# A change to a kernel

A Trainium2 kernel in Tile for eight cores. Each change is traced through the code before it is run; then its result is given, and at the end why.

## The inputs

From the reference program:

~~~python
D_MODEL = 1024
BATCH = 1
SEQ = 256
DEPTH = 2
N_A = DEPTH // 2
N_B = DEPTH - N_A
N_DENSE = (DEPTH + 1) // 2
N_MOE = DEPTH // 2
MEM_LEN = 256
HEAD_DIM = 64
MEM_HEADS = 4
MEM_DIM = MEM_HEADS * HEAD_DIM
MIX_DIM = D_MODEL - MEM_DIM
GLA_HEADS = 4
GLA_DV = MIX_DIM // GLA_HEADS
GLA_DK = GLA_DV // 2
GLA_KDIM = GLA_HEADS * GLA_DK
GLA_GATE_RANK = 16
GLA_GATE_NORM = 16.0
GLA_CHUNK = 64
DIFF_HEADS = MIX_DIM // (2 * HEAD_DIM)
DIFF_VDIM = 2 * HEAD_DIM
Q_BLOCK = 128
ROPE_THETA = 10000.0
FFN_DENSE = 2816
N_EXPERTS = 8
TOP_K = 2
FFN_EXPERT = 3584
MOE_BLOCK = 256
EPS = 1e-6
A_SPLITS = (GLA_KDIM, 2 * GLA_KDIM, 2 * GLA_KDIM + MIX_DIM, 2 * GLA_KDIM + 2 * MIX_DIM,
            2 * GLA_KDIM + 2 * MIX_DIM + GLA_GATE_RANK)
W_IN_A = 2 * GLA_KDIM + 2 * MIX_DIM + GLA_GATE_RANK + MEM_DIM
W_IN_B = MIX_DIM + MEM_DIM
kernel_name = "yoco_gla_diffattn_moe_memory"
_drawn_inputs = setup_float32
def setup_float32(seed: int = 0) -> dict:
    key = jax.random.key(0)
    ks = list(jax.random.split(key, 32))
    it = iter(ks)
    def normal(shape, scale):
        return jax.random.normal(next(it), shape, jnp.float32) * scale
    def w(shape, fan_in):
        return normal(shape, fan_in ** -0.5)
    def gain(shape):
        return 1.0 + normal(shape, 0.02)
    return {
        "x": normal((BATCH, SEQ, D_MODEL), 1.0),
        "mem": normal((BATCH, MEM_LEN, D_MODEL), 1.0),
        "g_mix": gain((DEPTH, D_MODEL)),
        "g_ffn": gain((DEPTH, D_MODEL)),
        "w_mem_kv": w((DEPTH, D_MODEL, 2 * MEM_DIM), D_MODEL),
        "w_out": w((DEPTH, D_MODEL, D_MODEL), D_MODEL),
        "w_in_a": w((N_A, D_MODEL, W_IN_A), D_MODEL),
        "w_gk_up": w((N_A, GLA_GATE_RANK, GLA_KDIM), GLA_GATE_RANK),
        "b_gk": normal((N_A, GLA_KDIM), 0.01),
        "g_gla": gain((N_A, GLA_DV)),
        "g_kv": gain((D_MODEL,)),
        "w_kv": w((D_MODEL, 2 * MIX_DIM), D_MODEL),
        "w_in_b": w((N_B, D_MODEL, W_IN_B), D_MODEL),
        "lambda_q1": normal((N_B, HEAD_DIM), 0.1),
        "lambda_k1": normal((N_B, HEAD_DIM), 0.1),
        "lambda_q2": normal((N_B, HEAD_DIM), 0.1),
        "lambda_k2": normal((N_B, HEAD_DIM), 0.1),
        "g_subln": gain((N_B, DIFF_VDIM)),
        "w_dense_gate": w((N_DENSE, D_MODEL, FFN_DENSE), D_MODEL),
        "w_dense_up": w((N_DENSE, D_MODEL, FFN_DENSE), D_MODEL),
        "w_dense_down": w((N_DENSE, FFN_DENSE, D_MODEL), FFN_DENSE),
        "w_router": w((N_MOE, D_MODEL, N_EXPERTS), D_MODEL),
        "w_exp_gate": w((N_MOE, N_EXPERTS, D_MODEL, FFN_EXPERT), D_MODEL),
        "w_exp_up": w((N_MOE, N_EXPERTS, D_MODEL, FFN_EXPERT), D_MODEL),
        "w_exp_down": w((N_MOE, N_EXPERTS, FFN_EXPERT, D_MODEL), FFN_EXPERT),
        "g_final": gain((D_MODEL,)),
    }
def setup_float32(seed=0):
    import zlib
    import numpy as np
    out = dict(_drawn_inputs(seed))
    spreads = {}
    factors = {'b_gk': 8.0, 'g_kv': 3.203, 'g_subln': 2.723, 'g_final': 2.809}
    for name, (base, spread) in spreads.items():
        noise = np.random.default_rng([zlib.crc32(name.encode()), seed]).standard_normal(out[name].shape)
        drawn = base * np.exp(spread * noise) if base else spread * noise
        out[name] = __import__('jax').numpy.asarray(drawn.astype(out[name].dtype))
    for name, factor in factors.items():
        out[name] = (out[name] * factor).astype(out[name].dtype)
    return out
def setup_inputs():
    return {k: jnp.asarray(v).astype(jnp.bfloat16) for k, v in setup_float32(0).items()}
~~~

## The kernel

This version passes the check below. Parts that the changes do not touch are left out, as marked.

~~~python
import contextlib
import math
import numpy as np
import ml_dtypes
import concourse.bass as bass
from concourse import mybir
ALL = ("core_a", "core_b", "hbm")
BF = mybir.dt.bfloat16
F32 = mybir.dt.float32
F16 = mybir.dt.float16
I32 = mybir.dt.int32
ACT = mybir.ActivationFunctionType
OP = mybir.AluOpType
AX = mybir.AxisListType
ENG = mybir.EngineType
EPS = 1e-6
GROUPS = [list(range(8))]
LAMBDA_INIT = 0.8 - 0.6 * math.exp(-0.3)
BLOCKS = ((0, 96), (96, 80), (176, 80))
MAXCAP = 256
KS = range(8)
def input_shard_spec():
    return {
        "w_exp_gate": (None, ALL, None, None),
        "w_exp_up": (None, ALL, None, None),
        "w_exp_down": (None, ALL, None, None),
        "w_dense_gate": (None, None, ALL),
        "w_dense_up": (None, None, ALL),
        "w_dense_down": (None, ALL, None),
        "w_out": (None, None, ALL),
        "w_in_b": (None, None, ALL),
        "w_router": (None, ALL, None),
        "w_mem_kv": (None, None, ALL),
    }
# ... lines 35 to 68 left out
def kernel(tc, ins, outs):
    nc = tc.nc
    V, S, P, T, Y = nc.vector, nc.scalar, nc.gpsimd, nc.tensor, nc.sync
    pid = nc.partition_id()
    head = pid // 2
    half = pid % 2
    cf_np, ct_np, cb_np = _constants()
    ct_d = nc.inline_tensor(ct_np, name="cst_f16")
    cf_d = nc.inline_tensor(cf_np, name="cst_f32")
    cb_d = nc.inline_tensor(cb_np, name="cst_bf16")
    keep = contextlib.ExitStack()
    keep.enter_context(tc.manual_schedule(engines={ENG.SP, ENG.Activation, ENG.DVE, ENG.PE}))
    pc = keep.enter_context(tc.sbuf_pool(name="pc", bufs=1))
    pe = keep.enter_context(tc.sbuf_pool(name="pe", bufs=1))
    ps = keep.enter_context(tc.psum_pool(name="ps", bufs=8))
    early = contextlib.ExitStack()
    pw = early.enter_context(tc.sbuf_pool(name="pw", bufs=1))
    pt = early.enter_context(tc.sbuf_pool(name="pt", bufs=10))
    def psum(shape, dt=F32):
        return ps.tile(shape, dt, name="ps", tag="ps")
    def mm(out, lhsT, rhs, start=True, stop=True):
        return T.matmul(out, lhsT, rhs, start=start, stop=stop)
    tags = {}
    for t, names in {
        "A": "xpo mixA yR mixB", "B": "mem x1A x2A", "C": "junk0 memT yS wr",
        "E": "w_gq w_q1", "F": "w_v0 w_k1", "G": "w_g0 w_v1", "H": "wo0 wo1", "I": "xrT x2T",
    }.items():
        for n_ in names.split():
            tags[n_] = t
    def wt(name, shape, dt=BF):
        return pw.tile(shape, dt, name=name, tag=tags.get(name, name))
    def tmp(name, shape, dt=F32):
        return pt.tile(shape, dt, name=name, tag="t")
    queue = []
    def ld(out, in_, depth=0):
        i = Y.dma_start(out=out, in_=in_)
        if depth and len(queue) >= depth:
            tc.add_manual_dep(i.ins, queue[-depth], mybir.DependencyInfo(
                mybir.DependencyClass.Sync, mybir.DependencyReason.DATA))
        queue.append(i.ins.name)
    def preload(name):
        tc.keep_in_program_order(S.preload_act_table_set(name))
    preload("natural_log_exp_and_others")
    wm = pc.tile([128, 512], BF, name="wm")
    V.memset(wm[:], 1.0)
    w_dg = wt("w_dg", [128, 8, 352])
    w_du = wt("w_du", [128, 8, 352])
    w_dd = wt("w_dd", [128, 3, 1024])
    xin = ins["x"]
    xpo = wt("xpo", [128, 2, 1024])
    cb = pc.tile([128, 1216], BF, name="cb")
    cbv = cb_d[bass.ds(pid, 1), :, :].rearrange("o p f -> (o p) f")
    cf = wt("cf", [128, 16], F32)
    ct = wt("ct", [128, 512], F16)
    gst = wt("gst", [16, 128])
    gst2 = wt("gst2", [32, 128])
    wa = ins["w_in_a"][0].rearrange("(k p) n -> p k n", p=128)
    w_gq = wt("w_gq", [128, 8, 272])
# ... lines 127 to 129 left out
    mem = wt("mem", [128, 2, 1024])
    wml = wt("wml", [128, 2, 8, 64])
    w_q0 = wt("w_q0", [128, 8, 96])
    w_v0 = wt("w_v0", [128, 8, 192])
    ggla = wt("ggla", [128, 192])
    w_g0 = wt("w_g0", [128, 8, 192])
    wo0 = wt("wo0", [128, 4, 2, 128])
    wod = ins["w_out"]
    xres = wt("xres", [128, 2, 128])
    ld(cb[:, 0:128], cbv[:, 0:128])
    ld(xpo[:, 1, :], xin[0, bass.ds(half * 128, 128), :])
    ld(gst[0:16, :], ins["g_mix"].rearrange("l (k p) -> (l k) p", p=128))
    ld(xpo[:, 0, :], xin[0, 0:128, :])
    ld(mem[:], ins["mem"][0].rearrange("(b p) d -> p b d", p=128))
    ld(w_gq[:], wa[:, :, 2304:2576])
    ld(wml[:], ins["w_mem_kv"].rearrange("l (p k) n -> p l k n", k=8))
    ld(wgk[:], ins["w_gk_up"][0][:, bass.ds(head * 96, 96)])
    ld(bgk[:], ins["b_gk"][:, bass.ds(head * 96, 96)], 8)
    ld(cb[:, 128:512], cbv[:, 128:512], 8)
    ld(w_k0[:], wa[:, :, bass.ds(head * 96 + 384, 96)], 8)
    ld(w_q0[:], wa[:, :, bass.ds(head * 96, 96)], 7)
    ld(cf[:], cf_d[bass.ds(pid, 1), :, :].rearrange("o p f -> (o p) f"), 6)
    for k in (0, 4):
        ld(w_v0[:, k:k + 4, :], wa[:, k:k + 4, bass.ds(head * 192 + 768, 192)], 5)
    ld(ggla[:], ins["g_gla"][0].partition_broadcast(128), 4)
    for k in (0, 4):
        ld(w_g0[:, k:k + 4, :], wa[:, k:k + 4, bass.ds(head * 192 + 1536, 192)], 4)
    ld(gst2[0:16, :], ins["g_ffn"].rearrange("l (k p) -> (l k) p", p=128), 4)
    ld(gst2[16:24, :], ins["g_kv"].rearrange("(k p) -> k p", p=128), 4)
    ld(gst2[24:32, :], ins["g_final"].rearrange("(k p) -> k p", p=128), 4)
    ident, triu, ones, dmask = cb[:, 0:128], cb[:, 128:256], cb[:, 256:384], cb[:, 384:512]
    ld(wo0[:, :, 0, :], wod[0][0:768, :].rearrange("(h r) n -> r h n", r=192)[0:128], 4)
    ld(wo0[0:64, :, 1, :], wod[0][0:768, :].rearrange("(h r) n -> r h n", r=192)[128:192], 4)
    ld(wo0[64:128, :, 1, :], wod[0][768:1024, :].rearrange("(h r) n -> r h n", r=64), 4)
    ld(xres[:], xin[0][:, bass.ds(pid * 128, 128)].rearrange("(b p) d -> p b d", p=128), 4)
    lqk = wt("lqk", [128, 4, 64])
    for i, n in enumerate(["lambda_q1", "lambda_k1", "lambda_q2", "lambda_k2"]):
        ld(lqk[:, i, :], ins[n][0].partition_broadcast(128), 6)
    gsub = wt("gsub", [128, 128])
    ld(gsub[:], ins["g_subln"][0].partition_broadcast(128), 6)
    w_r = wt("w_r", [128, 8])
    ld(w_r[:], ins["w_router"][0], 6)
    gp = wt("gp", [128, 2, 8])
    ld(gp[:, 0, :], ins["g_mix"][1].rearrange("(p k) -> p k", k=8), 6)
    ld(gp[:, 1, :], ins["g_kv"].rearrange("(p k) -> p k", k=8), 6)
    for w_, d_ in ((w_dg, ins["w_dense_gate"]), (w_du, ins["w_dense_up"])):
        dv = d_[0].rearrange("(k p) n -> p k n", p=128)
        for k in (0, 4):
            ld(w_[:, k:k + 4, :], dv[:, k:k + 4, :], 4)
    def load_l1():
        ld(w_q1[:], ins["w_in_b"][0].rearrange("(p k) n -> p k n", k=8), 4)
        wkv = ins["w_kv"].rearrange("(p k) n -> p k n", k=8)
        for k in (0, 4):
            ld(w_k1[:, k:k + 4, :], wkv[:, k:k + 4, bass.ds(pid * 128, 128)], 4)
        for k in (0, 4):
            ld(w_v1[:, k:k + 4, :], wkv[:, k:k + 4, bass.ds((pid * 128 + 768) % 1536, 128)], 4)
        for i in range(2):
            ld(w_dd[:, i, :], ins["w_dense_down"][0][128 * i:128 * i + 128, :], 4)
        ld(w_dd[0:96, 2, :], ins["w_dense_down"][0][256:352, :], 4)
        ld(ct[:], ct_d[bass.ds(pid, 1), :, :].rearrange("o p f -> (o p) f"), 4)
        ld(cb[:, 512:1216], cbv[:, 512:1216], 4)
        for i in range(2):
            ld_gu(weg[i], egd, i)
            ld_gu(weu[i], eud, i)
# ... lines 194 to 196 left out
    weg_t = pe.tile([128, 7, 8, 512], BF, name="weg")
    weg = [weg_t[:, i] for i in range(7)]
    weu = [pe.tile([128, 8, 512], BF, name="weu%d" % i) for i in range(4)]
    def ld_gu(t, d, i):
        for k in range(0, 8, 2):
            ld(t[:, k:k + 2, :], d[:, k:k + 2, 512 * i:512 * i + 512], 4)
    eps = pc.tile([128, 1], F32, name="eps")
    V.memset(eps[:], EPS)
    id16 = pc.tile([128, 128], F16, name="id16")
# ... lines 206 to 208 left out
    identf = wt("identf", [128, 128], F32)
    P.tensor_copy(identf[:], ident)
    def warm(n):
        w_ps = psum([128, 512])
        for _ in range(n):
            mm(w_ps[:], wm[:, 0:128], wm[:])
    warm(7)
    gT = pc.tile([128, 48], F32, name="gT")
    def gains(src, a, b):
        g_ps = psum([128, b - a], BF)
        T.transpose(g_ps[:], src[:], cb[0:b - a, 0:b - a])
        V.tensor_copy(gT[:, a:b], g_ps[:])
    gains(gst, 0, 16)
    n_rs = [0]
    def rstd_of(out, ss, n, scale=None):
        n_rs[0] += 1
        t = pc.tile(list(out.shape), F32, name="rs_tmp%d" % n_rs[0])
        S.activation(t[:], ss, ACT.Ln, bias=eps[0:out.shape[0], :], scale=1.0 / n if scale is None else scale)
        S.activation(out, t[:], ACT.Exp, scale=-0.5)
    def bcast_rows(rs, name, m=128):
        dg = tmp(name + "d", [128, 2, 128], F16)
        for b in range(2):
            V.tensor_scalar(dg[:, b, :], id16[:], rs[:, b:b + 1], None, OP.mult)
        o_ps = psum([m, 256])
        mm(o_ps[:], ones[:, 0:m], dg[:].rearrange("p b f -> p (b f)"))
        o = tmp(name, [m, 256])
        S.copy(o[:], o_ps[:])
        return o
    ss0 = wt("ss0", [128, 2], F32)
    junk0 = wt("junk0", [128, 1024])
    junk = wt("junk", [128, 192])
    hgT = wt("hgT", [128, 8, 256], F16)
    r0 = wt("r0", [128, 2], F32)
    S.activation(junk0[:], xpo[:, 1, :], ACT.Square, accum_out=ss0[:, 1:2])
    S.activation(junk0[:], xpo[:, 0, :], ACT.Square, accum_out=ss0[:, 0:1])
    rstd_of(r0[:], ss0[:], 1024)
    tps = {}
    for b in (1, 0):
        tp = tps[b] = psum([128, 8, 128], BF)
        for k in KS:
            T.transpose(tp[:, k, :], xpo[:, b, 128 * k:128 * k + 128], ident)
    def hg(b):
        for k0 in (0, 4):
            V.tensor_tensor(hgT[:, k0:k0 + 4, 128 * b:128 * b + 128], tps[b][:, k0:k0 + 4, :],
                            gT[:, k0:k0 + 4].unsqueeze(2).broadcast_to([128, 4, 128]), OP.mult)
# ... lines 254 to 258 left out
    memT = wt("memT", [128, 8, 256], F16)
# ... lines 260 to 288 left out
    kvb = wt("kvb", [128, 256], F16)
# ... lines 290 to 295 left out
    qT_ps = psum([96, 128])
    for k in KS:
        mm(qT_ps[:], w_q0[:, k, :], hgT[:, k, 128:256], k == 0, k == 7)
    def exchange(pairs):
        with tc.collective(replica_groups=GROUPS, shared_outs=[p[1] for p in pairs], sems=len(pairs)) as cc:
            incs = []
            for sem, (kind, dst, src, pat) in zip(cc.sems, pairs):
                incs.append(cc.remote_dma_broadcast_einops(dst, src, remote_sem=sem, **{kind: pat},
                                                           **({"sizes": {"k": 8}} if pat is REMAP else {})))
            for sem, inc, (kind, dst, src, pat) in zip(cc.sems, incs, pairs):
                cc.wait_inc(sem, inc, acquire=[dst])
    GATHER = "R p f -> S p R f"
    REMAP = "R (a k) f -> S (R a) k f"
    kvm = wt("kvm", [128, 8, 256], F16)
    exchange([("repeat", kvm[:], kvb[:], GATHER)])
    QS = 96 ** -0.5
    rfac = wt("rfac", [128, 4], F32)
    rown = r0[:, 1:2]
    V.tensor_scalar(rfac[:, 0:1], rown, -1.0, None, OP.mult)
    V.tensor_scalar(rfac[:, 1:2], rown, 0.125, None, OP.mult)
    V.tensor_scalar(rfac[:, 2:3], rown, rown, QS * QS / 192.0, OP.mult, OP.mult)
    V.tensor_scalar(rfac[:, 3:4], rown, rown, QS, OP.mult, OP.mult)
    gg = wt("gg", [128, 192], F32)
    P.tensor_scalar(gg[:], ggla[:], rfac[:, 3:4], None, OP.mult)
    rp = wt("rp", [128, 1], F32)
    P.tensor_tensor(rp[:], r0[:, 0:1], cf[:, 0:1], OP.mult)
    gk = tmp("gk", [96, 256])
    V.scalar_tensor_tensor(gk[:], z_ps[:], 0.0, zl[:], OP.min, OP.subtract)
    B = tmp("B", [96, 256])
    for b in (1, 0):
        V.tensor_tensor_scan(B[:, 128 * b:128 * b + 128], onesf[0:96, :], gk[:, 128 * b:128 * b + 128], 0.0, OP.mult, OP.add)
    I16 = 1.0 / 16.0
    Bo = B[:, 128:256]
    Bc = tmp("Bc", [96, 128])
    V.tensor_tensor(Bc[:].rearrange("p (c t) -> p c t", c=2), Bo.rearrange("p (c t) -> p c t", c=2),
                    B[:, 159:224:64].unsqueeze(2).broadcast_to([96, 2, 64]), OP.subtract)
    pb = wt("pb", [96, 1], F32)
    V.tensor_scalar(pb[:], B[:, 127:128], I16, None, OP.mult)
# ... lines 334 to 396 left out
    V.reduce_max(mx[:], sm_ps[:], AX.X)
    V.tensor_scalar(mx[:], mx[:], rfac[:, 1:2], -1.0, OP.mult, OP.mult)
    sg = tmp("sg", [128, 192])
    V.tensor_tensor(sg[:], g_ps[:], eg[:], OP.mult)
    pm = wt("pm", [128, 256], F16)
    sme = wt("sme", [128, 1], F32)
    S.activation(pm[:], sm_ps[:], ACT.Exp, bias=mx[:], scale=rfac[:, 1:2], accum_out=sme[:])
    so = wt("so", [128, 1], F32)
    S.activation(junk[:, 0:192], o_ps[:], ACT.Square, accum_out=so[:])
    ro = wt("ro", [128, 1], F32)
    rstd_of(ro[:], so[:], 192, rfac[:, 2:3])
    pmT_ps = psum([128, 2, 128], F16)
    for b in range(2):
        T.transpose(pmT_ps[:, b, :], pm[:, 128 * b:128 * b + 128], id16[:])
    V.tensor_tensor(sg[:], sg[:], gg[:], OP.mult)
    vm = wt("vm", [128, 2, 64], F16)
    V.tensor_copy(vm[:], vm_ps[:])
    pmT = wt("pmT", [128, 2, 128], F16)
    V.tensor_copy(pmT[:], pmT_ps[:])
    V.reciprocal(sme[:], sme[:])
    mo_ps = psum([128, 64])
    for b in range(2):
        mm(mo_ps[:], pmT[:, b, :], vm[:, b, :], b == 0, b == 1)
    mix = wt("mix", [128, 256], F16)
    V.scalar_tensor_tensor(mix[:, 0:192], o_ps[:], ro[:], sg[:], OP.mult, OP.mult)
    V.tensor_scalar(mix[:, 192:256], mo_ps[:], sme[:], None, OP.mult)
    mixT_ps = psum([128, 2, 128], F16)
    for b in (0, 1):
        T.transpose(mixT_ps[:, b, :], mix[:, 128 * b:128 * b + 128], id16[:])
    mixT = wt("mixT", [128, 2, 128], F16)
    V.tensor_copy(mixT[:], mixT_ps[:])
    mixA = wt("mixA", [128, 8, 256], F16)
    exchange([("repeat", mixA[:], mixT[:].rearrange("p b f -> p (b f)"), GATHER)])
    w_q1 = wt("w_q1", [128, 8, 128])
    w_k1 = wt("w_k1", [128, 8, 128])
    w_v1 = wt("w_v1", [128, 8, 128])
    load_l1()
    isd, ism = cf[:, 1:2], cf[:, 2:3]
    gains(gst2, 16, 48)
    gown = wt("gown", [128, 6], F32)
# ... lines 437 to 449 left out
    x1p = x1_ps[:].rearrange("p a t -> p (a t)")
    def sumsq_part(x_ps, name):
        sq = wt("sq_" + name, [128, 256])
        S.activation(sq[:], x_ps, ACT.Square)
        s_ps = psum([128, 2])
        for b in range(2):
            mm(s_ps[:, b:b + 1], sq[:, 128 * b:128 * b + 128], ones[:, 0:1])
        s_ = wt("ssp_" + name, [128, 2], F32)
        S.copy(s_[:], s_ps[:])
        return s_
    x1g = wt("x1g", [128, 256], F16)
    V.tensor_scalar(x1g[:], x1p, gown[:, 2:3], None, OP.mult)
    ssp1 = sumsq_part(x1p, "x1")
    x1T = wt("x1T", [128, 256], F32)
    V.tensor_copy(x1T[:], x1p)
    x1A = wt("x1A", [128, 8, 256], F16)
    ssA1 = wt("ssA1", [128, 8, 2], F32)
    exchange([("repeat", x1A[:], x1g[:], GATHER), ("repeat", ssA1[:], ssp1[:], GATHER)])
    gsc = wt("gsc", [128, 2, 8])
    V.tensor_copy(gsc[:, 0, :], gp[:, 0, :])
    V.tensor_scalar(gsc[:, 1, :], gp[:, 1, :], isd, None, OP.mult)
    w_qh = wt("w_qh", [128, 8, 128], F16)
    w_kh = wt("w_kh", [128, 8, 128], F16)
    w_vh = wt("w_vh", [128, 8, 128], F16)
    for src, dst, i in ((w_q1, w_qh, 0), (w_k1, w_kh, 1), (w_v1, w_vh, 1)):
        V.tensor_tensor(dst[:], src[:], gsc[:, i, :].unsqueeze(2).broadcast_to([128, 8, 128]), OP.mult)
    warm(12)
    def rstd_gathered(ssA, name):
        s_ = wt("ssum_" + name, [128, 2], F32)
        V.tensor_reduce(s_[:], ssA[:].rearrange("p r b -> p b r"), AX.X, OP.add)
        r_ = wt("rs_" + name, [128, 2], F32)
        rstd_of(r_[:], s_[:], 1024)
        return r_
    rs1 = rstd_gathered(ssA1, "x1")
    M = (128, 128, 96)
    hd = wt("hd", [128, 3, 256], F16)
    Gp, Up, gs, es, sr = {}, {}, {}, {}, {}
    for i, m in enumerate(M):
        Gp[i] = psum([128, 256])
        for k in KS:
            if i == 1 and k == 4:
                rb1 = bcast_rows(rs1, "rb1")
# ... lines 492 to 503 left out
    for i, m in enumerate(M):
        V.tensor_tensor(gs[i][0:m, :], gs[i][0:m, :], rb1[0:m, :], OP.mult)
        V.tensor_tensor(es[i][0:m, :], gs[i][0:m, :], es[i][0:m, :], OP.mult)
        V.tensor_tensor(hd[0:m, i, :], Up[i][0:m, :], es[i][0:m, :], OP.mult)
    yS = wt("yS", [128, 8, 256], F16)
    y_ps = [psum([128, 2, 256]) for j in range(4)]
    for i, m in enumerate(M):
        for j in range(4):
            for jj in range(2):
                c = 128 * (2 * j + jj)
                mm(y_ps[j][:, jj, :], w_dd[0:m, i, c:c + 128], hd[0:m, i, :], i == 0 and jj == 0, i == 2 and jj == 1)
    for j in range(4):
        if j % 2:
            S.copy(yS[:, 2 * j:2 * j + 2, :], y_ps[j][:])
        else:
            V.tensor_copy(yS[:, 2 * j:2 * j + 2, :], y_ps[j][:])
    yR = wt("yR", [128, 8, 256], F16)
    exchange([("rearrange", yR[:], yS[:], "R p S f -> S p R f")])
    wo1 = wt("wo1", [128, 8, 128])
    ld(wo1[:], wod[1].rearrange("(p k) n -> p k n", k=8), 4)
    for i in range(2, 7):
        ld_gu(weg[i], egd, i)
        if i < 4:
            ld_gu(weu[i], eud, i)
    wr = wt("wr", [128, 2, 8, 128], F16)
    for i, src in enumerate((w_qh, w_kh)):
        s4 = src[:].rearrange("p k (a b c) -> p (k a) b c", a=2, b=2)
        d4 = wr[:, i].rearrange("p k (a b c) -> p (k a) b c", a=2, b=2)
        for bb in range(2):
            S.copy(d4[:, :, bb, :], s4[:, :, 1 - bb, :])
    x2_ps = psum([128, 256])
    mm(x2_ps[:], identf[:], x1T[:], True, False)
    warm(8)
    for r in KS:
        mm(x2_ps[:], ident, yR[:, r, :], False, r == 7)
    x2b = wt("x2b", [128, 256], F16)
    V.tensor_copy(x2b[:], x2_ps[:])
    ssp2 = sumsq_part(x2_ps[:], "x2")
    x2T = wt("x2T", [128, 256], F32)
    V.tensor_copy(x2T[:], x2_ps[:])
    x2A = wt("x2A", [128, 8, 256], F16)
    ssA2 = wt("ssA2", [128, 8, 2], F32)
    exchange([("repeat", x2A[:], x2b[:], REMAP), ("repeat", ssA2[:], ssp2[:], GATHER)])
    kv1 = wt("kv1", [128, 4, 256], F16)
    P.tensor_copy(kv1[64:128, 0:2, :], kvm[64:128, bass.ds(half * 2, 2), :])
    P.tensor_copy(kv1[64:128, 2:4, :], kvm[64:128, bass.ds(half * 2 + 4, 2), :])
    KM_ps = psum([128, 256])
    for a in range(2):
        sel_m = cb[64:128, 1088:1216] if a == 0 else cb[64:128, 0:128]
        mm(KM_ps[:], sel_m, kv1[64:128, a, :], a == 0, a == 1)
    KM = wt("KM", [128, 256], F16)
    V.tensor_scalar(KM[:], KM_ps[:], ism, None, OP.mult)
    VM_ps = psum([128, 2, 2, 64], F16)
    for b in range(2):
        for a in range(2):
            T.transpose(VM_ps[:, b, a, :], kv1[64:128, 2 + a, 128 * b:128 * b + 128],
                        id16[64:128, 64:128])
    VM = wt("VM", [128, 2, 128], F16)
    V.tensor_scalar(VM[:], VM_ps[:].rearrange("p b a f -> p b (a f)"), ism, None, OP.mult)
    lam = wt("lam", [128, 2], F32)
    lj = wt("lj", [128, 64], F32)
    for i in range(2):
        V.scalar_tensor_tensor(lj[:], lqk[:, 2 * i, :], 1.0, lqk[:, 2 * i + 1, :], OP.mult, OP.mult, accum_out=lam[:, i:i + 1])
    S.activation(lam[:], lam[:], ACT.Exp)
    nlam = wt("nlam", [128, 1], F32)
    V.tensor_tensor(nlam[:], lam[:, 1:2], lam[:, 0:1], OP.subtract)
    V.tensor_scalar(nlam[:], nlam[:], -LAMBDA_INIT, isd, OP.add, OP.mult)
    V.tensor_scalar(nlam[:], nlam[:], ism, None, OP.add)
    gv = wt("gv", [128, 128], F32)
    P.tensor_scalar(gv[:], gsub[:], isd, 1.0 - LAMBDA_INIT, OP.mult, OP.mult)
    P.tensor_scalar(gv[:], gv[:], ism, None, OP.add)
    wrf = wt("wrf", [128, 8], F32)
    P.tensor_scalar(wrf[:], w_r[:], gown[:, 3:4], None, OP.mult)
    nh = wt("nh", [128, 1], F32)
    P.tensor_scalar(nh[:], isd, -0.5, None, OP.mult)
    warm(9)
    def proj(w, add=None):
        o = psum([128, 256])
        for k in KS:
            mm(o[:], w[:, k, :], x2A[:, k, :], k == 0, k == 7 and add is None)
        if add is not None:
            mm(o[:], id16[:], add[:], False, True)
        return o
    def roped(name, a, r, c, s_):
        t1 = tmp(name + "1", [128, 256])
        t2 = tmp(name + "2", [128, 256])
        V.tensor_tensor(t1[:], a[:], c, OP.mult)
        V.tensor_tensor(t2[:], r[:], s_, OP.mult)
        o = wt(name, [128, 256], F16)
        V.tensor_tensor(o[:], t1[:], t2[:], OP.add)
        return o
# ... lines 595 to 688 left out
    mixB = wt("mixB", [128, 8, 256], F16)
# ... lines 690 to 709 left out
    x3A = pc.tile([128, 8, 256], F16, name="x3A")
# ... lines 711 to 714 left out
    r3 = pc.tile([128, 2], F32, name="r3")
    rstd_of(r3[:].unsqueeze(2), lt[:, :, 8:9], 1024)
    gate = pc.tile([128, 2], F32, name="gate")
    sel = pc.tile([128, 2], BF, name="sel")
# ... lines 719 to 721 left out
    ex = pc.tile([128, 4], F32, name="ex")
    nl1 = wt("nl1", [128, 2], F32)
    lj8 = wt("lj8", [128, 8], F32)
    for b in range(2):
        V.max(t8[:, b, :], lt[:, b, 0:8])
        V.scalar_tensor_tensor(lj8[:], lt[:, b, 0:8], 1.0, cf[:, 4:12], OP.mult, OP.mult, accum_out=le[:, b:b + 1])
    V.tensor_tensor(selr[:], le[:], t8[:, :, 1], OP.is_ge)
    V.tensor_copy(sel[:], selr[:])
    pos_ps = psum([128, 3])
    mm(pos_ps[:, 2:3], ones, sel[:, 0:1], True, False)
    mm(pos_ps[:, 2:3], ones, sel[:, 1:2], False, True)
    mm(pos_ps[:, 0:1], triu, sel[:, 0:1])
    mm(pos_ps[:, 1:2], triu, sel[:, 1:2], True, False)
    mm(pos_ps[:, 1:2], ones, sel[:, 0:1], False, True)
    cnt_i = pc.tile([128, 1], I32, name="cnt_i")
    V.tensor_copy(cnt_i[:], pos_ps[:, 2:3])
    engines = (ENG.PE, ENG.Activation, ENG.DVE)
    pos = pc.tile([128, 2], F32, name="pos")
    V.tensor_tensor(pos[:], pos_ps[:, 0:2], selr[:], OP.mult)
    iota_i = pc.tile([128, MAXCAP], I32, name="iota_i")
    P.iota(iota_i[:], [[1, MAXCAP]], base=1, channel_multiplier=0)
    iota = pc.tile([128, MAXCAP], F32, name="iota")
    P.tensor_copy(iota[:], iota_i[:])
    Dr = pc.tile([128, 2, MAXCAP], F16, name="Dr")
    for b in range(2):
        V.tensor_scalar(Dr[:, b, :], iota[:], pos[:, b:b + 1], r3[:, b:b + 1], OP.is_equal, OP.mult)
    more = nc.values_load(cnt_i[0:1, 0:1], engines=engines, min_val=0, max_val=MAXCAP)
    V.tensor_scalar(nl1[:], t8[:, :, 0], -1.0, None, OP.mult)
    V.tensor_tensor(nl1[:], nl1[:], r3[:], OP.mult)
    for b in range(2):
        S.activation(ex[:, b:b + 1], t8[:, b, 1:2], ACT.Exp, bias=nl1[:, b:b + 1], scale=r3[:, b:b + 1])
        S.activation(ex[:, 2 + b:3 + b], le[:, b:b + 1], ACT.Exp, bias=nl1[:, b:b + 1], scale=r3[:, b:b + 1])
    Dg = pc.tile([128, 2, MAXCAP], BF, name="Dg")
    early.close()
    pd = keep.enter_context(tc.sbuf_pool(name="pd", bufs=1, reuse_waits="tile"))
    for i in (4, 5, 6):
        weu.append(pd.tile([128, 8, 512], BF, name="weu%d" % i))
        ld_gu(weu[i], eud, i)
    wed = [[pd.tile([128, 14, 512], BF, name="wed%d%d" % (n, q)) for q in range(2)] for n in range(2)]
    for n in range(2):
        for q in range(2):
            for i in range(0, 14, 2):
                ld(wed[n][q][:, i:i + 2, :], edd[:, 14 * q + i:14 * q + i + 2, 512 * n:512 * n + 512], 4)
    xsT = pd.tile([128, 8, 96], BF, name="xsT")
    DgT = pd.tile([96, 256], BF, name="DgT")
    hE = pd.tile([128, 28, 96], BF, name="hE")
    sgE = [pd.tile([128, 384], F32, name="sgE%d" % i) for i in range(2)]
    ysb = pd.tile([96, 2, 512], BF, name="ysb")
    oS = pd.tile([128, 2, 8, 128], BF, name="oS")
    w0 = weg[0].rearrange("p k f -> p (k f)")
    oR = w0[:, 0:2048].rearrange("p (n s f) -> p n s f", n=2, s=8)
    yA = weg_t[0:32, 1:3].rearrange("p i k f -> p (i k f)").rearrange("p (r f) -> p r f", r=8)
    x3v = x3A[:].rearrange("p r (b f) -> p r b f", b=2)
    selm = cb[:, 1024:1088]
    preload("silu_and_others")
    def gate_weights():
        V.tensor_scalar(ex[:, 0:2], ex[:, 0:2], 1.0, None, OP.add)
        V.reciprocal(ex[:, 0:2], ex[:, 0:2])
        V.tensor_tensor(gate[:], ex[:, 0:2], ex[:, 2:4], OP.mult)
        for b in range(2):
            V.tensor_scalar(Dg[:, b, :], iota[:], pos[:, b:b + 1], gate[:, b:b + 1], OP.is_equal, OP.mult)
    def gate_up(j0, w, first=False):
        for i in (0, 4):
            xs_ps = psum([128, 4, w])
            for jj in range(4):
                for b in range(2):
                    mm(xs_ps[:, jj, :], x3v[:, i + jj, b, :], Dr[:, b, j0:j0 + w], b == 0, b == 1)
            V.tensor_tensor(xsT[:, i:i + 4, 0:w], xs_ps[:],
                            gT[:, 24 + i:28 + i].unsqueeze(2).broadcast_to([128, 4, w]), OP.mult)
        if first:
            gate_weights()
        for i in range(7):
            G_ps = psum([128, 4, w])
            U_ps = psum([128, 4, w])
            for wgt, o in ((weg, G_ps), (weu, U_ps)):
                for c in range(4):
                    for k in KS:
                        mm(o[:, c, :], wgt[i][:, k, 128 * c:128 * c + 128], xsT[:, k, 0:w], k == 0, k == 7)
            if i == 1:
                dt_ps = psum([128, 2, 128], BF)
                for b in range(2):
                    T.transpose(dt_ps[0:w, b, :], Dg[:, b, j0:j0 + w], ident)
                V.tensor_copy(DgT[0:w, :], dt_ps[0:w].rearrange("p b f -> p (b f)"))
            gs = sgE[i % 2][:, 0:4 * w].rearrange("p (a f) -> p a f", a=4)
            S.activation(gs, G_ps[:], ACT.Silu)
            V.tensor_tensor(hE[:, 4 * i:4 * i + 4, 0:w], gs, U_ps[:], OP.mult)
    def down(n, w, between=None):
        y_ps = psum([128, 512])
        for i in range(28):
            if i == 7 and between:
                between()
            mm(y_ps[0:w, :], hE[:, i, 0:w], wed[n][i // 14][:, i % 14, :], i == 0, i == 27)
        S.copy(ysb[0:w, n, 0:256], y_ps[0:w, 0:256])
        V.tensor_copy(ysb[0:w, n, 256:512], y_ps[0:w, 256:512])
    def combine(n, w, add):
        ov = oS[:, n].rearrange("p s (k t) -> p k s t", k=4)
        for k in range(0, 4, 2):
            c_ps = psum([128, 2, 256])
            for kk in range(2):
                mm(c_ps[:, kk, :], ysb[0:w, n, 128 * (k + kk):128 * (k + kk) + 128], DgT[0:w, :])
            for kk in range(2):
                src = c_ps[:, kk, :].rearrange("p (s t) -> p s t", s=8)
                if add:
                    V.tensor_tensor(ov[:, k + kk], src, ov[:, k + kk], OP.add)
                elif kk:
                    S.copy(ov[:, k + kk], src)
                else:
                    V.tensor_copy(ov[:, k + kk], src)
    gate_up(*BLOCKS[0], first=True)
    preload("natural_log_exp_and_others")
    down(0, BLOCKS[0][1])
    down(1, BLOCKS[0][1], lambda: combine(0, BLOCKS[0][1], False))
    combine(1, BLOCKS[0][1], False)
    with tc.If(more > BLOCKS[0][1], preferred_fallthrough_block=False):
        preload("silu_and_others")
        for j0, w in BLOCKS[1:]:
            gate_up(j0, w)
            for n in range(2):
                down(n, w)
                combine(n, w, True)
        preload("natural_log_exp_and_others")
    exchange([("rearrange", oR[:, n], oS[:, n], "R p S f -> S p R f") for n in range(2)])
    xf_ps = psum([128, 8, 32])
    for k in KS:
        for b in range(2):
            mm(xf_ps[:, k, :], x3v[:, k, b, :], selm[:, 32 * b:32 * b + 32], k == 0 and b == 0, False)
    for n in range(2):
        for r in KS:
            mm(xf_ps[:, 4 * n:4 * n + 4, :].rearrange("p k t -> p (k t)"), ident, oR[:, n, r, :], False, n == 1 and r == 7)
    sqf = pd.tile([128, 8, 32], BF, name="sqf")
    S.activation(sqf[:], xf_ps[:], ACT.Square)
    yf = pd.tile([128, 8, 32], F16, name="yf")
    V.tensor_tensor(yf[:], xf_ps[:], gT[:, 40:48].unsqueeze(2).broadcast_to([128, 8, 32]), OP.mult)
    sf_ps = psum([32, 1])
    for k in KS:
        mm(sf_ps[:], sqf[:, k, :], ones[:, 0:1], k == 0, k == 7)
    yt_ps = psum([32, 8, 128], F16)
    for k in KS:
        T.transpose(yt_ps[:, k, :], yf[:, k, :], id16[:])
    rf = pd.tile([32, 1], F32, name="rf")
    rstd_of(rf[:], sf_ps[:], 1024)
    yt = pd.tile([32, 1024], BF, name="yt")
# ... lines 864 to 869 left out
~~~

## The check

Each version is built for the chip and then run in the instruction-level simulator with its race detector on. The run must end, and the outputs must be finite and agree with the reference within bounds. A version can fail by a data race, a semaphore race, a deadlock, NaN or inf, wrong values, a read of memory that it has not written, or a refusal by the build. The simulator fills memory that was never written with NaN and refuses most reads of bytes that still belong to an earlier tile. Tile gives a tile its slot at its first write; tiles of one tag take their slots in the order in which the code first writes them, while other ready work may be reordered; a deadlock over slots is found when the kernel is built.

## Change 1, to the kernel above

~~~diff
--- before.py
+++ after.py
@@ -16,7 +16,7 @@
 EPS = 1e-6
 GROUPS = [list(range(8))]
 LAMBDA_INIT = 0.8 - 0.6 * math.exp(-0.3)
-BLOCKS = ((0, 96), (96, 80), (176, 80))
+BLOCKS = ((0, 88), (88, 84), (172, 84))
 MAXCAP = 256
 KS = range(8)
 def input_shard_spec():
@@ -77,7 +77,7 @@
     cf_d = nc.inline_tensor(cf_np, name="cst_f32")
     cb_d = nc.inline_tensor(cb_np, name="cst_bf16")
     keep = contextlib.ExitStack()
-    keep.enter_context(tc.manual_schedule(engines={ENG.SP, ENG.Activation, ENG.DVE, ENG.PE}))
+    keep.enter_context(tc.manual_schedule(engines={ENG.SP, ENG.Activation, ENG.DVE, ENG.PE, ENG.Pool}))
     pc = keep.enter_context(tc.sbuf_pool(name="pc", bufs=1))
     pe = keep.enter_context(tc.sbuf_pool(name="pe", bufs=1))
     ps = keep.enter_context(tc.psum_pool(name="ps", bufs=8))
@@ -90,8 +90,8 @@
         return T.matmul(out, lhsT, rhs, start=start, stop=stop)
     tags = {}
     for t, names in {
-        "A": "xpo mixA yR mixB", "B": "mem x1A x2A", "C": "junk0 memT yS wr",
-        "E": "w_gq w_q1", "F": "w_v0 w_k1", "G": "w_g0 w_v1", "H": "wo0 wo1", "I": "xrT x2T",
+        "A": "xpo mixA yR mixB", "B": "mem x1A x2A", "C": "junk0 memT yS",
+        "E": "w_gq w_q1", "F": "w_v0 w_k1", "G": "w_g0 w_v1", "D": "w_du wr", "H": "wo0 wo1", "I": "xrT x2T",
     }.items():
         for n_ in names.split():
             tags[n_] = t
@@ -107,7 +107,7 @@
                 mybir.DependencyClass.Sync, mybir.DependencyReason.DATA))
         queue.append(i.ins.name)
     def preload(name):
-        tc.keep_in_program_order(S.preload_act_table_set(name))
+        S.preload_act_table_set(name)
     preload("natural_log_exp_and_others")
     wm = pc.tile([128, 512], BF, name="wm")
     V.memset(wm[:], 1.0)
@@ -147,13 +147,23 @@
     ld(bgk[:], ins["b_gk"][:, bass.ds(head * 96, 96)], 8)
     ld(cb[:, 128:512], cbv[:, 128:512], 8)
     ld(w_k0[:], wa[:, :, bass.ds(head * 96 + 384, 96)], 8)
-    ld(w_q0[:], wa[:, :, bass.ds(head * 96, 96)], 7)
+    ld(ggla[:], ins["g_gla"][0].partition_broadcast(128), 8)
+    ld(w_q0[:], wa[:, :, bass.ds(head * 96, 96)], 8)
     ld(cf[:], cf_d[bass.ds(pid, 1), :, :].rearrange("o p f -> (o p) f"), 6)
     for k in (0, 4):
         ld(w_v0[:, k:k + 4, :], wa[:, k:k + 4, bass.ds(head * 192 + 768, 192)], 5)
-    ld(ggla[:], ins["g_gla"][0].partition_broadcast(128), 4)
     for k in (0, 4):
         ld(w_g0[:, k:k + 4, :], wa[:, k:k + 4, bass.ds(head * 192 + 1536, 192)], 4)
+    lqk = wt("lqk", [128, 4, 64])
+    for i, n in enumerate(["lambda_q1", "lambda_k1", "lambda_q2", "lambda_k2"]):
+        ld(lqk[:, i, :], ins[n][0].partition_broadcast(128), 8)
+    gsub = wt("gsub", [128, 128])
+    ld(gsub[:], ins["g_subln"][0].partition_broadcast(128), 8)
+    w_r = wt("w_r", [128, 8])
+    ld(w_r[:], ins["w_router"][0], 8)
+    gp = wt("gp", [128, 2, 8])
+    ld(gp[:, 0, :], ins["g_mix"][1].rearrange("(p k) -> p k", k=8), 8)
+    ld(gp[:, 1, :], ins["g_kv"].rearrange("(p k) -> p k", k=8), 8)
     ld(gst2[0:16, :], ins["g_ffn"].rearrange("l (k p) -> (l k) p", p=128), 4)
     ld(gst2[16:24, :], ins["g_kv"].rearrange("(k p) -> k p", p=128), 4)
     ld(gst2[24:32, :], ins["g_final"].rearrange("(k p) -> k p", p=128), 4)
@@ -162,20 +172,10 @@
     ld(wo0[0:64, :, 1, :], wod[0][0:768, :].rearrange("(h r) n -> r h n", r=192)[128:192], 4)
     ld(wo0[64:128, :, 1, :], wod[0][768:1024, :].rearrange("(h r) n -> r h n", r=64), 4)
     ld(xres[:], xin[0][:, bass.ds(pid * 128, 128)].rearrange("(b p) d -> p b d", p=128), 4)
-    lqk = wt("lqk", [128, 4, 64])
-    for i, n in enumerate(["lambda_q1", "lambda_k1", "lambda_q2", "lambda_k2"]):
-        ld(lqk[:, i, :], ins[n][0].partition_broadcast(128), 6)
-    gsub = wt("gsub", [128, 128])
-    ld(gsub[:], ins["g_subln"][0].partition_broadcast(128), 6)
-    w_r = wt("w_r", [128, 8])
-    ld(w_r[:], ins["w_router"][0], 6)
-    gp = wt("gp", [128, 2, 8])
-    ld(gp[:, 0, :], ins["g_mix"][1].rearrange("(p k) -> p k", k=8), 6)
-    ld(gp[:, 1, :], ins["g_kv"].rearrange("(p k) -> p k", k=8), 6)
     for w_, d_ in ((w_dg, ins["w_dense_gate"]), (w_du, ins["w_dense_up"])):
         dv = d_[0].rearrange("(k p) n -> p k n", p=128)
-        for k in (0, 4):
-            ld(w_[:, k:k + 4, :], dv[:, k:k + 4, :], 4)
+        for k in range(0, 8, 2):
+            ld(w_[:, k:k + 2, :], dv[:, k:k + 2, :], 4)
     def load_l1():
         ld(w_q1[:], ins["w_in_b"][0].rearrange("(p k) n -> p k n", k=8), 4)
         wkv = ins["w_kv"].rearrange("(p k) n -> p k n", k=8)
@@ -234,6 +234,10 @@
         o = tmp(name, [m, 256])
         S.copy(o[:], o_ps[:])
         return o
+    iota_i = pc.tile([128, MAXCAP], I32, name="iota_i")
+    P.iota(iota_i[:], [[1, MAXCAP]], base=1, channel_multiplier=0)
+    iota = pc.tile([128, MAXCAP], F32, name="iota")
+    P.tensor_copy(iota[:], iota_i[:])
     ss0 = wt("ss0", [128, 2], F32)
     junk0 = wt("junk0", [128, 1024])
     junk = wt("junk", [128, 192])
@@ -306,8 +310,6 @@
                 cc.wait_inc(sem, inc, acquire=[dst])
     GATHER = "R p f -> S p R f"
     REMAP = "R (a k) f -> S (R a) k f"
-    kvm = wt("kvm", [128, 8, 256], F16)
-    exchange([("repeat", kvm[:], kvb[:], GATHER)])
     QS = 96 ** -0.5
     rfac = wt("rfac", [128, 4], F32)
     rown = r0[:, 1:2]
@@ -315,10 +317,10 @@
     V.tensor_scalar(rfac[:, 1:2], rown, 0.125, None, OP.mult)
     V.tensor_scalar(rfac[:, 2:3], rown, rown, QS * QS / 192.0, OP.mult, OP.mult)
     V.tensor_scalar(rfac[:, 3:4], rown, rown, QS, OP.mult, OP.mult)
-    gg = wt("gg", [128, 192], F32)
-    P.tensor_scalar(gg[:], ggla[:], rfac[:, 3:4], None, OP.mult)
     rp = wt("rp", [128, 1], F32)
-    P.tensor_tensor(rp[:], r0[:, 0:1], cf[:, 0:1], OP.mult)
+    V.tensor_tensor(rp[:], r0[:, 0:1], cf[:, 0:1], OP.mult)
+    kvm = wt("kvm", [128, 8, 256], F16)
+    exchange([("repeat", kvm[:], kvb[:], GATHER)])
     gk = tmp("gk", [96, 256])
     V.scalar_tensor_tensor(gk[:], z_ps[:], 0.0, zl[:], OP.min, OP.subtract)
     B = tmp("B", [96, 256])
@@ -408,7 +410,7 @@
     pmT_ps = psum([128, 2, 128], F16)
     for b in range(2):
         T.transpose(pmT_ps[:, b, :], pm[:, 128 * b:128 * b + 128], id16[:])
-    V.tensor_tensor(sg[:], sg[:], gg[:], OP.mult)
+    V.scalar_tensor_tensor(sg[:], sg[:], rfac[:, 3:4], ggla[:], OP.mult, OP.mult)
     vm = wt("vm", [128, 2, 64], F16)
     V.tensor_copy(vm[:], vm_ps[:])
     pmT = wt("pmT", [128, 2, 128], F16)
@@ -466,13 +468,23 @@
     ssA1 = wt("ssA1", [128, 8, 2], F32)
     exchange([("repeat", x1A[:], x1g[:], GATHER), ("repeat", ssA1[:], ssp1[:], GATHER)])
     gsc = wt("gsc", [128, 2, 8])
-    V.tensor_copy(gsc[:, 0, :], gp[:, 0, :])
-    V.tensor_scalar(gsc[:, 1, :], gp[:, 1, :], isd, None, OP.mult)
+    P.tensor_copy(gsc[:, 0, :], gp[:, 0, :])
+    P.tensor_scalar(gsc[:, 1, :], gp[:, 1, :], isd, None, OP.mult)
     w_qh = wt("w_qh", [128, 8, 128], F16)
     w_kh = wt("w_kh", [128, 8, 128], F16)
     w_vh = wt("w_vh", [128, 8, 128], F16)
     for src, dst, i in ((w_q1, w_qh, 0), (w_k1, w_kh, 1), (w_v1, w_vh, 1)):
-        V.tensor_tensor(dst[:], src[:], gsc[:, i, :].unsqueeze(2).broadcast_to([128, 8, 128]), OP.mult)
+        P.tensor_tensor(dst[:], src[:], gsc[:, i, :].unsqueeze(2).broadcast_to([128, 8, 128]), OP.mult)
+    kv1 = wt("kv1", [128, 4, 256], F16)
+    P.tensor_copy(kv1[64:128, 0:2, :], kvm[64:128, bass.ds(half * 2, 2), :])
+    P.tensor_copy(kv1[64:128, 2:4, :], kvm[64:128, bass.ds(half * 2 + 4, 2), :])
+    gv = wt("gv", [128, 128], F32)
+    P.tensor_scalar(gv[:], gsub[:], isd, 1.0 - LAMBDA_INIT, OP.mult, OP.mult)
+    P.tensor_scalar(gv[:], gv[:], ism, None, OP.add)
+    wrf = wt("wrf", [128, 8], F32)
+    P.tensor_scalar(wrf[:], w_r[:], gown[:, 3:4], None, OP.mult)
+    nh = wt("nh", [128, 1], F32)
+    P.tensor_scalar(nh[:], isd, -0.5, None, OP.mult)
     warm(12)
     def rstd_gathered(ssA, name):
         s_ = wt("ssum_" + name, [128, 2], F32)
@@ -517,6 +529,12 @@
             S.copy(yS[:, 2 * j:2 * j + 2, :], y_ps[j][:])
         else:
             V.tensor_copy(yS[:, 2 * j:2 * j + 2, :], y_ps[j][:])
+    wr = wt("wr", [128, 2, 8, 128], F16)
+    for i, src in enumerate((w_qh, w_kh)):
+        s4 = src[:].rearrange("p k (a b c) -> p (k a) b c", a=2, b=2)
+        d4 = wr[:, i].rearrange("p k (a b c) -> p (k a) b c", a=2, b=2)
+        for bb in range(2):
+            S.copy(d4[:, :, bb, :], s4[:, :, 1 - bb, :])
     yR = wt("yR", [128, 8, 256], F16)
     exchange([("rearrange", yR[:], yS[:], "R p S f -> S p R f")])
     wo1 = wt("wo1", [128, 8, 128])
@@ -525,28 +543,6 @@
         ld_gu(weg[i], egd, i)
         if i < 4:
             ld_gu(weu[i], eud, i)
-    wr = wt("wr", [128, 2, 8, 128], F16)
-    for i, src in enumerate((w_qh, w_kh)):
-        s4 = src[:].rearrange("p k (a b c) -> p (k a) b c", a=2, b=2)
-        d4 = wr[:, i].rearrange("p k (a b c) -> p (k a) b c", a=2, b=2)
-        for bb in range(2):
-            S.copy(d4[:, :, bb, :], s4[:, :, 1 - bb, :])
-    x2_ps = psum([128, 256])
-    mm(x2_ps[:], identf[:], x1T[:], True, False)
-    warm(8)
-    for r in KS:
-        mm(x2_ps[:], ident, yR[:, r, :], False, r == 7)
-    x2b = wt("x2b", [128, 256], F16)
-    V.tensor_copy(x2b[:], x2_ps[:])
-    ssp2 = sumsq_part(x2_ps[:], "x2")
-    x2T = wt("x2T", [128, 256], F32)
-    V.tensor_copy(x2T[:], x2_ps[:])
-    x2A = wt("x2A", [128, 8, 256], F16)
-    ssA2 = wt("ssA2", [128, 8, 2], F32)
-    exchange([("repeat", x2A[:], x2b[:], REMAP), ("repeat", ssA2[:], ssp2[:], GATHER)])
-    kv1 = wt("kv1", [128, 4, 256], F16)
-    P.tensor_copy(kv1[64:128, 0:2, :], kvm[64:128, bass.ds(half * 2, 2), :])
-    P.tensor_copy(kv1[64:128, 2:4, :], kvm[64:128, bass.ds(half * 2 + 4, 2), :])
     KM_ps = psum([128, 256])
     for a in range(2):
         sel_m = cb[64:128, 1088:1216] if a == 0 else cb[64:128, 0:128]
@@ -569,13 +565,19 @@
     V.tensor_tensor(nlam[:], lam[:, 1:2], lam[:, 0:1], OP.subtract)
     V.tensor_scalar(nlam[:], nlam[:], -LAMBDA_INIT, isd, OP.add, OP.mult)
     V.tensor_scalar(nlam[:], nlam[:], ism, None, OP.add)
-    gv = wt("gv", [128, 128], F32)
-    P.tensor_scalar(gv[:], gsub[:], isd, 1.0 - LAMBDA_INIT, OP.mult, OP.mult)
-    P.tensor_scalar(gv[:], gv[:], ism, None, OP.add)
-    wrf = wt("wrf", [128, 8], F32)
-    P.tensor_scalar(wrf[:], w_r[:], gown[:, 3:4], None, OP.mult)
-    nh = wt("nh", [128, 1], F32)
-    P.tensor_scalar(nh[:], isd, -0.5, None, OP.mult)
+    x2_ps = psum([128, 256])
+    mm(x2_ps[:], identf[:], x1T[:], True, False)
+    warm(6)
+    for r in KS:
+        mm(x2_ps[:], ident, yR[:, r, :], False, r == 7)
+    x2b = wt("x2b", [128, 256], F16)
+    V.tensor_copy(x2b[:], x2_ps[:])
+    ssp2 = sumsq_part(x2_ps[:], "x2")
+    x2T = wt("x2T", [128, 256], F32)
+    V.tensor_copy(x2T[:], x2_ps[:])
+    x2A = wt("x2A", [128, 8, 256], F16)
+    ssA2 = wt("ssA2", [128, 8, 2], F32)
+    exchange([("repeat", x2A[:], x2b[:], REMAP), ("repeat", ssA2[:], ssp2[:], GATHER)])
     warm(9)
     def proj(w, add=None):
         o = psum([128, 256])
@@ -738,13 +740,9 @@
     engines = (ENG.PE, ENG.Activation, ENG.DVE)
     pos = pc.tile([128, 2], F32, name="pos")
     V.tensor_tensor(pos[:], pos_ps[:, 0:2], selr[:], OP.mult)
-    iota_i = pc.tile([128, MAXCAP], I32, name="iota_i")
-    P.iota(iota_i[:], [[1, MAXCAP]], base=1, channel_multiplier=0)
-    iota = pc.tile([128, MAXCAP], F32, name="iota")
-    P.tensor_copy(iota[:], iota_i[:])
     Dr = pc.tile([128, 2, MAXCAP], F16, name="Dr")
     for b in range(2):
-        V.tensor_scalar(Dr[:, b, :], iota[:], pos[:, b:b + 1], r3[:, b:b + 1], OP.is_equal, OP.mult)
+        V.tensor_scalar(Dr[:, b, 0:BLOCKS[0][1]], iota[:, 0:BLOCKS[0][1]], pos[:, b:b + 1], r3[:, b:b + 1], OP.is_equal, OP.mult)
     more = nc.values_load(cnt_i[0:1, 0:1], engines=engines, min_val=0, max_val=MAXCAP)
     V.tensor_scalar(nl1[:], t8[:, :, 0], -1.0, None, OP.mult)
     V.tensor_tensor(nl1[:], nl1[:], r3[:], OP.mult)
@@ -767,6 +765,7 @@
     hE = pd.tile([128, 28, 96], BF, name="hE")
     sgE = [pd.tile([128, 384], F32, name="sgE%d" % i) for i in range(2)]
     ysb = pd.tile([96, 2, 512], BF, name="ysb")
+    yT = pd.tile([128, 2, 4, 96], BF, name="yT")
     oS = pd.tile([128, 2, 8, 128], BF, name="oS")
     w0 = weg[0].rearrange("p k f -> p (k f)")
     oR = w0[:, 0:2048].rearrange("p (n s f) -> p n s f", n=2, s=8)
@@ -780,6 +779,9 @@
         V.tensor_tensor(gate[:], ex[:, 0:2], ex[:, 2:4], OP.mult)
         for b in range(2):
             V.tensor_scalar(Dg[:, b, :], iota[:], pos[:, b:b + 1], gate[:, b:b + 1], OP.is_equal, OP.mult)
+        w0_ = BLOCKS[0][1]
+        for b in range(2):
+            V.tensor_scalar(Dr[:, b, w0_:], iota[:, w0_:], pos[:, b:b + 1], r3[:, b:b + 1], OP.is_equal, OP.mult)
     def gate_up(j0, w, first=False):
         for i in (0, 4):
             xs_ps = psum([128, 4, w])
@@ -806,14 +808,21 @@
             S.activation(gs, G_ps[:], ACT.Silu)
             V.tensor_tensor(hE[:, 4 * i:4 * i + 4, 0:w], gs, U_ps[:], OP.mult)
     def down(n, w, between=None):
-        y_ps = psum([128, 512])
+        yT_ps = psum([128, 4, w])
         for i in range(28):
-            if i == 7 and between:
+            if i == 4 and between:
                 between()
-            mm(y_ps[0:w, :], hE[:, i, 0:w], wed[n][i // 14][:, i % 14, :], i == 0, i == 27)
-        S.copy(ysb[0:w, n, 0:256], y_ps[0:w, 0:256])
-        V.tensor_copy(ysb[0:w, n, 256:512], y_ps[0:w, 256:512])
+            for k in range(4):
+                mm(yT_ps[:, k, :], wed[n][i // 14][:, i % 14, 128 * k:128 * k + 128], hE[:, i, 0:w],
+                   i == 0 and k == 0, i == 27 and k == 3)
+        S.copy(yT[:, n, 0:2, 0:w], yT_ps[:, 0:2, :])
+        V.tensor_copy(yT[:, n, 2:4, 0:w], yT_ps[:, 2:4, :])
     def combine(n, w, add):
+        y_ps = psum([128, 4, 128], BF)
+        for k in range(4):
+            T.transpose(y_ps[0:w, k, :], yT[:, n, k, 0:w], ident)
+        S.copy(ysb[0:w, n, 0:256], y_ps[0:w, 0:2, :].rearrange("p k f -> p (k f)"))
+        V.tensor_copy(ysb[0:w, n, 256:512], y_ps[0:w, 2:4, :].rearrange("p k f -> p (k f)"))
         ov = oS[:, n].rearrange("p s (k t) -> p k s t", k=4)
         for k in range(0, 4, 2):
             c_ps = psum([128, 2, 256])
@@ -831,6 +840,12 @@
     preload("natural_log_exp_and_others")
     down(0, BLOCKS[0][1])
     down(1, BLOCKS[0][1], lambda: combine(0, BLOCKS[0][1], False))
+    xr_ps = psum([128, 8, 32])
+    for k in KS:
+        for b in range(2):
+            mm(xr_ps[:, k, :], x3v[:, k, b, :], selm[:, 32 * b:32 * b + 32], b == 0, b == 1)
+    xr = pd.tile([128, 8, 32], F16, name="xr")
+    S.copy(xr[:], xr_ps[:])
     combine(1, BLOCKS[0][1], False)
     with tc.If(more > BLOCKS[0][1], preferred_fallthrough_block=False):
         preload("silu_and_others")
@@ -842,9 +857,7 @@
         preload("natural_log_exp_and_others")
     exchange([("rearrange", oR[:, n], oS[:, n], "R p S f -> S p R f") for n in range(2)])
     xf_ps = psum([128, 8, 32])
-    for k in KS:
-        for b in range(2):
-            mm(xf_ps[:, k, :], x3v[:, k, b, :], selm[:, 32 * b:32 * b + 32], k == 0 and b == 0, False)
+    mm(xf_ps[:].rearrange("p k t -> p (k t)"), id16[:], xr[:].rearrange("p k t -> p (k t)"), True, False)
     for n in range(2):
         for r in KS:
             mm(xf_ps[:, 4 * n:4 * n + 4, :].rearrange("p k t -> p (k t)"), ident, oR[:, n, r, :], False, n == 1 and r == 7)
~~~

### Trace

**1. The hunks in order.**
- `BLOCKS` becomes (0,88), (88,84), (172,84).
- `ENG.Pool` joins `manual_schedule`.
- `wr` leaves tag C and shares new tag D with `w_du`.
- `preload` drops `keep_in_program_order`.
- Small loads (`ggla`, `lqk`, `gsub`, `w_r`, `gp`) move earlier; `w_dg`/`w_du` load in four pieces each.
- `iota_i`, `iota` are written early.
- `kvm` exchange goes after `rfac` and `rp`; `rp` moves to Vector; `gg` disappears into a `scalar_tensor_tensor`.
- `gsc`, `w_qh`, `w_kh`, `w_vh` move to GpSimd; `kv1`, `gv`, `wrf`, `nh` move up.
- `wr` copies go before the `yR` exchange; the x2 block goes after KM, VM, `lam`, `nlam`.
- `Dr` is written in two parts.
- `down` yields a transposed result `yT`; `combine` transposes it back.
- `xr` holds the x3 selection; one identity matmul seeds `xf_ps`.

**2. Block arithmetic.** 88+84=172 and 172+84=256=`MAXCAP`, so the ranges tile 0..255 without a gap. The condition `more > BLOCKS[0][1]` now tests 88, matching the first width. Every w is at most 96, so `xsT`, `hE`, `DgT`, `ysb`, `yT` hold it. `sgE` uses 4*88=352 of 384. `G_ps` takes 4*88*4=1408 bytes, inside a 2048-byte bank.

**3. Tag D.** `w_du` is 8*352*2=5632 bytes and `wr` 2*8*128*2=4096, so the slot suffices. `w_du` is first written by its loads; `wr` by `S.copy(d4[...])` after the `y_ps` copies. Could `wr` be waiting on a `w_du` reader that comes later? The dense up projection supplies `Up[i]`, consumed into `hd` before `yS`, so its readers precede `wr`. The exact Up matmuls are in lines 492 to 503, left out, but `Up[i]` is read on the next printed lines. Tag C now ends at `yS`, without a successor.

**4. Loads.** Each `ld` with depth adds a dependency on `queue[-depth]`, an entry already issued. At the moved `ggla`, eleven earlier loads exist (nine without a depth, then more), so index -8 exists. The edge always points backward in the SP order, so it cannot form a cycle by itself. The moved tiles have single-name tags and wait for no earlier tile. `for k in range(0, 8, 2)` covers 0:2, 2:4, 4:6, 6:8, all eight rows of both weights.

**5. `gg` and `rp`.** Old: sg*(ggla*rfac3). New: `V.scalar_tensor_tensor(sg[:], sg[:], rfac[:, 3:4], ggla[:], OP.mult, OP.mult)`, the same product. Both tensors are in SBUF from partition 0, with a per-partition fp32 scalar. `rfac` is filled on Vector before. `rp` reads `r0[:, 0:1]` and `cf[:, 0:1]`; the `cf` load depends only on earlier input loads, so Vector cannot block it.

**6. GpSimd in program order.** Does the fixed order produce a wait on something behind it? Of the printed ones, first come `identf` (needs `cb` load), then `iota`, `iota_i` copy. After the x1 exchange come `gsc` (needs `gp`, `isd`), then the three products (need `w_q1`, `w_k1`, `w_v1`, loaded by `load_l1()` above), then `kv1` (needs `kvm`, exchanged far above), `gv`, `wrf`, `nh`. `gown[:, 3:4]` is prepared in lines partly left out (437 to 449), printed ahead of `gown[:, 2:3]` in `x1g`; that column 3 is filled there is not shown. Every other producer lies above its reader. All operands are SBUF; the Trainium skill's PSUM page forbids GpSimd only PSUM. `kv1` keeps partitions 64..127 on both sides.

**7. `wr`, KM, VM and x2.** `wr` reads `w_qh` and `w_kh`, written on GpSimd above. `KM_ps` reads `kv1` and `cb[64:128, 1088:1216]`, loaded in `load_l1`. Vector does KM, VM and `nlam`, then `x2b`; PE does KM, VM, then `x2_ps`. Is there a circular wait with the yR exchange? KM and VM use no `yR`, and `x2_ps` follows `exchange(... yR ...)`. PSUM: `KM_ps`, `VM_ps`, `x2_ps` and the warm tile follow four `y_ps` tiles whose copies to `yS` stand above, so slots are returned by instructions already issued. `x2_ps` starts with `identf` and accumulates eight `yR` slices; warm writes its own bank.

**8. `Dr` halves.** First trip reads `Dr[:, b, 0:88]`, written before `values_load`. `gate_weights()` runs in the first `gate_up` after both xs groups and writes `Dr[:, b, 88:256]` from `iota[:, 88:]`. Inside the If the readers use 88:172 and 172:256. `pos`, `r3`, `iota` are in `pc`, still open. `iota` starts at 1 as before, so the slice comparison is unchanged.

**9. `down`.** `yT_ps` is [128,4,88], one bank, four column groups interleaved. Start is true only at i=0,k=0. At i=0,k=1 the question is whether a write without start adds to stale data: the first matmul cleared the bits over the whole bank in all four quadrants, as the PSUM page says, so columns 88..175 have clear bits and are overwritten. At i=14 the index is `wed[n][1][:, 0, ...]` and bits are set, so it adds. At i=27,k=3 stop. Orientation: wed slice [hidden,128 outputs] transposed times hE [hidden,w] gives [outputs,w]. The final copies fill k 0:2 and 2:4.

**10. `combine`.** `T.transpose(y_ps[0:w, k, :], yT[:, n, k, 0:w], ident)` takes [128,w] bf16 into [w,128] bf16, with 128 contiguous even elements, 1024 bytes in one bank. The skill's pairing rule is met by the even, unit-step run. `ysb` gets columns 0..255 and 256..511 in k order, matching `ysb[0:w, n, 128*(k+kk):...]`. Rounding to bf16 happens once; the transpose is exact.

**11. The `between` trip.** In `down(1)`, after i=3, PE runs `combine(0)`: transposes wait for the `yT[:, 0]` copies, issued by S and V at the end of `down(0)`; c_ps matmuls wait for `ysb` copies, next on those queues. The open `yT_ps` is a separate bank, so the transposes' clearing cannot touch it. About four tiles live, eight slots.

**12. `xr`.** `xr_ps` uses `b == 0, b == 1` for each k, eight groups finished one after another; later starts clear bits, not data. `xr` is fp16, and with x3 in fp16 a 0/1 selection is exact; the contents of `selm` come from `_constants`, left out. Then `id16` times `xr` writes all 256 columns with start, setting every bit, and the `oR` matmuls add. `xr` is written before the If and read after it.

**13. Space.** Growth in `pd` is `yT` 1536 and `xr` 512 bytes. `pd` printed, without the small `rf`: 24576+57344+1536+512+5376+3072+2048+1536+4096+512+512+512+2048=103680. `pe`: 57344+32768=90112. `pc` printed large tiles: 1024+2432+256+192+4096+1024+1024+1024+1024=12096, plus small ones. About 206.5 KB against about 212,800 bytes, above 5 KiB of room on printed tiles. `pw` loses `gg`.

**14. `preload`.** Activation is in `manual_schedule`, which names that engine's order as the written one; what the removed call adds beyond that is not printed. Silu is preceded by `silu_and_others`, the later Ln/Exp by the other set, in that written order.

**15. Weighing.** No fault was found. The riskiest access is the four interleaved groups in `yT_ps`; it opens with `i == 0 and k == 0` inside one bank. Remaining doubt sits with GpSimd's fixed order around the exchanges and with the left-out `gown` lines. The forecast is a pass.

Verdict before the run: it passes the check (chance of passing: 80 in 100).

### Result

The version passed the check.

## Why change 1 passed

A near version deadlocked:

~~~text
concourse.bass_interp.DeadlockException: Deadlock detected!
Tile ps_1997 (needed by I-1995, BassTileConditionalBlock from kernel.py::848) is waiting for a slot of tag 'ps' (without tag= or offset=, a tile's tag is its name) of pool 'ps' (bufs=8); only 1 of that tag's slots is held (by ps_1978), but this control-flow block can't start until as many are free as its body uses.
If the tiles on a line above must be live at the same time, raise bufs= for their tag or give some of them another tag.
Core 0, ins I-3526, InstRemoteDMABroadcastHostgenTriggerAnt from kernel.py::304 deadlocked waiting for instruction I-2036, InstMatmult from kernel.py::90 to complete in instruction I-3526
[cut]
~~~

From that version to this one:

~~~diff
--- before.py
+++ after.py
@@ -841,9 +841,11 @@
     down(0, BLOCKS[0][1])
     down(1, BLOCKS[0][1], lambda: combine(0, BLOCKS[0][1], False))
+    xr_ps = psum([128, 8, 32])
+    for k in KS:
+        for b in range(2):
+            mm(xr_ps[:, k, :], x3v[:, k, b, :], selm[:, 32 * b:32 * b + 32], b == 0, b == 1)
+    xr = pd.tile([128, 8, 32], F16, name="xr")
+    S.copy(xr[:], xr_ps[:])
     combine(1, BLOCKS[0][1], False)
-    xf_ps = psum([128, 8, 32])
-    for k in KS:
-        for b in range(2):
-            mm(xf_ps[:, k, :], x3v[:, k, b, :], selm[:, 32 * b:32 * b + 32], k == 0 and b == 0, False)
     with tc.If(more > BLOCKS[0][1], preferred_fallthrough_block=False):
         preload("silu_and_others")
@@ -855,4 +857,6 @@
         preload("natural_log_exp_and_others")
     exchange([("rearrange", oR[:, n], oS[:, n], "R p S f -> S p R f") for n in range(2)])
+    xf_ps = psum([128, 8, 32])
+    mm(xf_ps[:].rearrange("p k t -> p (k t)"), id16[:], xr[:].rearrange("p k t -> p (k t)"), True, False)
     for n in range(2):
         for r in KS:
~~~

The place most easily broken is the PSUM tile for the x3 selection, now computed ahead of `tc.If(more > BLOCKS[0][1], ...)`.

The near version opened `xf_ps` there with `k == 0 and b == 0, False` and left it accumulating. The `oR` matmuls and the reads into `sqf` and `yf` come only after the If and the exchange. Its message says the conditional block cannot start until as many `ps` slots are free as its body uses, with one held by `ps_1978`. That is `xf_ps`: its 16 matmuls account for the numbers between 1978 and the block's I-1995, and the first tile of the body is `ps_1997`. That rule comes from the message.

Each pass of the If's loop asks for 25 tiles: 17 in `gate_up`, 2 in `down` and 6 in `combine`. Seven free slots out of `bufs=8` were not enough. The block waited for `xf_ps`. That tile waited for `oR`, which comes from the exchange of `oS`, and the If's `combine(n, w, True)` writes `oS`. The stuck remote DMA I-3526 fits that circle; its matmul I-2036, numbered between the block's I-1995 and that DMA, is likely one in the If's body.

Here `S.copy(xr[:], xr_ps[:])` empties the bank into SBUF before the If, so its slot returns without anything behind the If. `xf_ps` is first written after the exchange, seeded by `id16[:], xr[:]`.

The trace in hindsight. The forecast was right, but no step tested the risk shown by the near version: a PSUM slot held across the If. Step 12 comes closest, "`xr` is written before the If and read after it"; it follows bits and values and does not ask which `ps` slots are free when the block starts. Step 11 counts slots only inside `down(1)`.

Step 4 is false in "nine without a depth": eight loads before `ggla` have no depth, three have depth 8, eleven in all, so its index conclusion stands.

Steps 3, 6 and 12 leaned on left-out lines (Up matmuls, `gown`, `selm`), and step 14 on a guess about written order. The pass settles the left-out lines, and the GpSimd order step 15 doubted, for the simulator; a chip run is not run.

To carry over. When work is hoisted ahead of a conditional block, check that no tile that its body does not use stays open across it in a slot of a tag all of whose slots the body needs, especially an accumulation whose end depends on that block's results.
